# A change to a kernel

A Trainium2 kernel in Tile for eight cores. Each change is traced through the code before it is run; then its result is given, and at the end why.

## The reference

~~~python
import math
import jax, jax.numpy as jnp
from jax import lax
import numpy as np
D_MODEL = 1024
BATCH = 1
SEQ = 256
DEPTH = 1
DEC_BATCH = 1
DEC_SEQ = 2048
PAST_LEN = 128
EPS = 1e-6
POOL_WINDOWS = (2, 4, 8, 16)
POOL_GROUPS = len(POOL_WINDOWS)
POOL_WIDTH = D_MODEL
POOL_GDIM = POOL_WIDTH // POOL_GROUPS
FOUR_GROUPS = 4
FOUR_WIDTH = D_MODEL // 2
FOUR_GDIM = FOUR_WIDTH // FOUR_GROUPS
ATTN_HEADS = 4
ATTN_WIDTH = D_MODEL // 2
HEAD_DIM = ATTN_WIDTH // ATTN_HEADS
N_MEM = 256
N_BRANCH = 3
IN_SPLITS = (POOL_WIDTH, POOL_WIDTH, FOUR_WIDTH, FOUR_WIDTH, ATTN_WIDTH, ATTN_WIDTH, N_BRANCH * D_MODEL)
IN_WIDTH = sum(IN_SPLITS)
kernel_name = "gated_pool_fourier_memxattn_encoder"
def rmsnorm(x, g):
    xf = x.astype(jnp.float32)
    r = lax.rsqrt(jnp.mean(xf * xf, axis=-1, keepdims=True) + EPS)
    return (xf * r * g.astype(jnp.float32)).astype(x.dtype)
def split_cols(z):
    offs = np.cumsum(IN_SPLITS)[:-1]
    return jnp.split(z, offs, axis=-1)
def pool_mixer(u, w_grp, scale):
    B, S, _ = u.shape
    ug = u.reshape(B, S, POOL_GROUPS, POOL_GDIM).astype(jnp.float32)
    cs = jnp.concatenate([jnp.zeros((B, 1, POOL_GROUPS, POOL_GDIM), jnp.float32), jnp.cumsum(ug, axis=1)], axis=1)
    t = np.arange(S)
    outs = []
    for g, w in enumerate(POOL_WINDOWS):
        half = w // 2
        lo = np.clip(t - half, 0, S)
        hi = np.clip(t + half, 0, S)
        cnt = jnp.asarray((hi - lo).astype(np.float32))[None, :, None]
        csg = cs[:, :, g]
        win_sum = jnp.take(csg, jnp.asarray(hi), axis=1) - jnp.take(csg, jnp.asarray(lo), axis=1)
        outs.append(win_sum / cnt - ug[:, :, g])
    p = jnp.stack(outs, axis=2).astype(u.dtype)
    y = jnp.einsum('bsgc,gcd->bsgd', p, w_grp).reshape(B, S, POOL_WIDTH)
    return y * scale
def fourier_mixer(u, w_grp):
    B, S, _ = u.shape
    uh = u.reshape(B, S, FOUR_GROUPS, FOUR_GDIM).astype(jnp.float32)
    f = jnp.fft.fftn(uh, axes=(1, 3), norm='ortho').real.astype(u.dtype)
    return jnp.einsum('bsgc,gcd->bsgd', f, w_grp).reshape(B, S, FOUR_WIDTH)
def memory_xattn(q, mem_n, w_kv):
    B, S, _ = q.shape
    kv = mem_n @ w_kv
    k, v = jnp.split(kv, 2, axis=-1)
    qh = q.reshape(B, S, ATTN_HEADS, HEAD_DIM)
    kh = k.reshape(B, N_MEM, ATTN_HEADS, HEAD_DIM)
    vh = v.reshape(B, N_MEM, ATTN_HEADS, HEAD_DIM)
    s = jnp.einsum('bshd,bmhd->bhsm', qh, kh).astype(jnp.float32) * (1.0 / math.sqrt(HEAD_DIM))
    p = jax.nn.softmax(s, axis=-1).astype(vh.dtype)
    o = jnp.einsum('bhsm,bmhd->bshd', p, vh)
    return o.reshape(B, S, ATTN_WIDTH)
def trunk(x, mem, norm_in, norm_mem, w_in, w_pool_grp, pool_scale, w_four_grp, w_kv,
          w_pool_out, w_four_out, w_attn_out, b_gate, w_o, norm_f):
    for l in range(DEPTH):
        xn = rmsnorm(x, norm_in[l])
        mn = rmsnorm(mem, norm_mem[l])
        pv, pg, fv, fg, q, ag, mg = split_cols(xn @ w_in[l])
        ya = (pool_mixer(pv, w_pool_grp[l], pool_scale[l]) * jax.nn.silu(pg)) @ w_pool_out[l]
        yb = (fourier_mixer(fv, w_four_grp[l]) * jax.nn.silu(fg)) @ w_four_out[l]
        yc = (memory_xattn(q, mn, w_kv[l]) * jax.nn.silu(ag)) @ w_attn_out[l]
        ga, gb, gc = jnp.split(jax.nn.sigmoid(mg + b_gate[l]), N_BRANCH, axis=-1)
        merged = ga * ya + gb * yb + gc * yc
        x = x + merged @ w_o[l]
    return rmsnorm(x, norm_f)
def setup_float32(seed: int = 0) -> dict:
    key = jax.random.key(0)
    ks = jax.random.split(key, 20)
    f32 = jnp.float32
    nrm = lambda k, shp, s: jax.random.normal(k, shp, f32) * s
    return {
        'x_prompt': nrm(ks[0], (BATCH, SEQ, D_MODEL), 1.0),
        'x_sample': nrm(ks[1], (DEC_BATCH, DEC_SEQ, D_MODEL), 1.0),
        'mem_prompt': nrm(ks[2], (BATCH, N_MEM, D_MODEL), 1.0),
        'mem_sample': nrm(ks[3], (DEC_BATCH, N_MEM, D_MODEL), 1.0),
        'norm_in': 1.0 + nrm(ks[4], (DEPTH, D_MODEL), 0.05),
        'norm_mem': 1.0 + nrm(ks[5], (DEPTH, D_MODEL), 0.05),
        'w_in': nrm(ks[6], (DEPTH, D_MODEL, IN_WIDTH), D_MODEL ** -0.5),
        'w_pool_grp': nrm(ks[7], (DEPTH, POOL_GROUPS, POOL_GDIM, POOL_GDIM), POOL_GDIM ** -0.5),
        'pool_scale': 1.0 + nrm(ks[8], (DEPTH, POOL_WIDTH), 0.05),
        'w_four_grp': nrm(ks[9], (DEPTH, FOUR_GROUPS, FOUR_GDIM, FOUR_GDIM), FOUR_GDIM ** -0.5),
        'w_kv': nrm(ks[10], (DEPTH, D_MODEL, 2 * ATTN_WIDTH), D_MODEL ** -0.5),
        'w_pool_out': nrm(ks[11], (DEPTH, POOL_WIDTH, D_MODEL), POOL_WIDTH ** -0.5),
        'w_four_out': nrm(ks[12], (DEPTH, FOUR_WIDTH, D_MODEL), FOUR_WIDTH ** -0.5),
        'w_attn_out': nrm(ks[13], (DEPTH, ATTN_WIDTH, D_MODEL), ATTN_WIDTH ** -0.5),
        'b_gate': nrm(ks[14], (DEPTH, N_BRANCH * D_MODEL), 0.1),
        'w_o': nrm(ks[15], (DEPTH, D_MODEL, D_MODEL), D_MODEL ** -0.5),
        'norm_f': 1.0 + nrm(ks[16], (D_MODEL,), 0.05),
    }
def reference_float32(x_prompt, x_sample, mem_prompt, mem_sample, norm_in, norm_mem, w_in, w_pool_grp,
              pool_scale, w_four_grp, w_kv, w_pool_out, w_four_out, w_attn_out, b_gate, w_o, norm_f):
    y_prompt = trunk(x_prompt, mem_prompt, norm_in, norm_mem, w_in, w_pool_grp, pool_scale, w_four_grp,
                     w_kv, w_pool_out, w_four_out, w_attn_out, b_gate, w_o, norm_f)
    y_sample = trunk(x_sample, mem_sample, norm_in, norm_mem, w_in, w_pool_grp, pool_scale, w_four_grp,
                     w_kv, w_pool_out, w_four_out, w_attn_out, b_gate, w_o, norm_f)
    return (y_prompt, y_sample)
_drawn_inputs = setup_float32
def setup_float32(seed=0):
    import zlib
    import numpy as np
    out = dict(_drawn_inputs(seed))
    spreads = {}
    factors = {'norm_mem': 8.0, 'pool_scale': 4.466, 'b_gate': 4.364}
    for name, (base, spread) in spreads.items():
        noise = np.random.default_rng([zlib.crc32(name.encode()), seed]).standard_normal(out[name].shape)
        drawn = base * np.exp(spread * noise) if base else spread * noise
        out[name] = __import__('jax').numpy.asarray(drawn.astype(out[name].dtype))
    for name, factor in factors.items():
        out[name] = (out[name] * factor).astype(out[name].dtype)
    return out
def setup_inputs():
    return {k: jnp.asarray(v).astype(jnp.bfloat16) for k, v in setup_float32(0).items()}
def reference(**inputs):
    out = reference_float32(**{k: v.astype(jnp.float32) for k, v in inputs.items()})
    return jax.tree.map(lambda v: v.astype(jnp.bfloat16), out)
~~~

## The kernel

This version passes the check below.

~~~python
from contextlib import ExitStack
import numpy as np
import ml_dtypes
import concourse.bass as bass
from concourse import mybir
from concourse.expressions import smax, smin
from concourse.libnrt import PhysicalAddress, logical_to_physical_core_id
from concourse.replica_groups import get_dma_mask_from_physical
BF = mybir.dt.bfloat16
F32 = mybir.dt.float32
ALU = mybir.AluOpType
ACT = mybir.ActivationFunctionType
AX = mybir.AxisListType
GROUPS = [list(range(8))]
NP_BF = ml_dtypes.bfloat16
EPS = 1e-6
WIN = (2, 4, 8, 16)
CA, CP, CB = 0, 128, 160
NT = 288
def input_shard_spec():
    s = ("core_a", "core_b", "hbm")
    return {"mem_prompt": (None, s, None), "mem_sample": (None, s, None)}
def _selection_tables():
    out = np.zeros((8, 113, 81), np.float32)
    for r in range(8):
        row = {}
        for o, base in ((0, max(128 * r - 8, 0)), (32, min(1912 - 128 * r, 1904))):
            for s in range(2):
                for q in range(16):
                    row.setdefault(base + 128 * s + q, o + 16 * s + q)
        a, b = 128 * r, 1920 - 128 * r
        for c, t in enumerate([*range(a - 8, a), *range(a + 128, a + 136), *range(b - 8, b), *range(b + 128, b + 136)]):
            if 0 <= t < 2048:
                out[r, row[t], c] = 1
        base = min(max(32 * r - 8, 0), 208)
        for c in range(48):
            t = 32 * r - 8 + c
            if 0 <= t < 256:
                out[r, 64 + t - base, 32 + c] = 1
        out[r, 112 if r == 0 else row[b + 128], 80] = 1
    return out.astype(NP_BF)
def _pair_table():
    p = np.arange(128)
    return np.concatenate([(p[:, None] % n == p[None, :] % n).astype(np.float32) for n in (64, 32)], axis=1)
def _dft_tables():
    S = 2048
    sc = 0.5 / np.sqrt(S * 128.0)
    t = np.arange(1024)
    out = np.zeros((8, 128, 8, 2, 130), np.float32)
    alt = np.zeros((8, 1, 130), np.float32)
    for r in range(8):
        s = 128 * r + np.arange(129)
        ang = 2 * np.pi * ((t[:, None] * s[None, :]) % S) / S
        c, n = np.cos(ang) * sc, np.sin(ang) * sc
        c[0] = (s % 2 == 0) * sc
        n[0] = 0
        out[r, :, :, 0, :129] = c.reshape(8, 128, 129).transpose(1, 0, 2)
        out[r, :, :, 1, :129] = n.reshape(8, 128, 129).transpose(1, 0, 2)
        alt[r, 0, :129] = (s % 2 == 1) * sc
    SP = 256
    scp = 0.5 / np.sqrt(SP * 128.0)
    tp = np.zeros((8, 128, 2, 64), np.float32)
    R, q = np.meshgrid(np.arange(8), np.arange(16), indexing="ij")
    for r in range(8):
        s = 32 * r + np.arange(32)
        for i in range(2):
            tok = (32 * R + 16 * i + q).reshape(-1)
            ang = 2 * np.pi * ((tok[:, None] * s[None, :]) % SP) / SP
            tp[r, :, i, :32] = np.cos(ang) * scp
            tp[r, :, i, 32:] = np.sin(ang) * scp
    return out.astype(NP_BF), alt.astype(NP_BF), tp.astype(NP_BF)
def _channel_table():
    k = np.arange(128)
    ang = 2 * np.pi * ((k[:, None] * k[None, :]) % 128) / 128
    return np.concatenate([np.cos(ang), np.sin(ang)], axis=1).astype(NP_BF)
def _count_table():
    out = np.zeros((8, 4, NT), np.float32)
    for r in range(8):
        toks = [(CA, 128 * r + np.arange(128), 2048), (CP, 32 * r + np.arange(32), 256),
                (CB, 1920 - 128 * r + np.arange(128), 2048)]
        for g, w in enumerate(WIN):
            for c0, t, S in toks:
                cnt = np.clip(t + w // 2, 0, S) - np.clip(t - w // 2, 0, S)
                out[r, g, c0:c0 + len(t)] = 1.0 / cnt
    return out
def kernel(tc, ins, outs):
    nc = tc.nc
    PEe, DV, AC, PO, SY = nc.tensor, nc.vector, nc.scalar, nc.gpsimd, nc.sync
    ORDERED = {mybir.EngineType.PE, mybir.EngineType.Activation, mybir.EngineType.DVE}
    selt = nc.inline_tensor(_selection_tables(), name="c_sel")
    dft, alt, dftp = _dft_tables()
    dftt = nc.inline_tensor(dft, name="c_dft")
    altt = nc.inline_tensor(alt, name="c_alt")
    dftpt = nc.inline_tensor(dftp, name="c_dftp")
    chant = nc.inline_tensor(_channel_table(), name="c_chan")
    cntt = nc.inline_tensor(_count_table(), name="c_cnt")
    identt = nc.inline_tensor(np.eye(128, dtype=np.float32).astype(NP_BF), name="c_ident")
    pairt = nc.inline_tensor(_pair_table(), name="c_pair")
    xs_in, xp_in = ins["x_sample"], ins["x_prompt"]
    w_in = ins["w_in"]
    with ExitStack() as es:
        cst = es.enter_context(tc.sbuf_pool(name="cst", bufs=1))
        wr = es.enter_context(tc.sbuf_pool(name="wr", bufs=8))
        act = es.enter_context(tc.sbuf_pool(name="act", bufs=1))
        tmp = es.enter_context(tc.sbuf_pool(name="tmp", bufs=3))
        early_stack = ExitStack()
        ear = early_stack.enter_context(tc.sbuf_pool(name="early", bufs=1))
        psp = es.enter_context(tc.psum_pool(name="ps", bufs=8))
        def ps(dt=F32):
            return psp.tile([128, 512 if dt == F32 else 1024], dt, tag="ps", name="ps")
        def wslot():
            return wr.tile([128, 8, 512], BF, tag="w", name="w")
        def wtile(src, nk=8, after=None):
            t = wslot()
            v = t[:] if nk == 8 else t[:].rearrange("p k n -> p (k n)").rearrange("p (k n) -> p k n", k=nk)
            d = SY.dma_start(out=v, in_=src.rearrange("(k p) n -> p k n", p=128))
            if after is not None:
                tc.add_manual_dep(d.ins, after.ins.name, mybir.DependencyInfo(mybir.DependencyClass.Sync, mybir.DependencyReason.DATA),
                                  reason="load behind the exchange")
            return v
        def win(c, after=None):
            return wtile(w_in[0, :, c * 512:(c + 1) * 512], after=after)
        xA = ear.tile([128, 1024], BF, name="xA")
        xB = ear.tile([128, 1024], BF, name="xB")
        xH = ear.tile([113, 1024], BF, name="xH")
        xP = ear.tile([32, 1024], BF, name="xP")
        mem = ear.tile([64, 1024], BF, name="mem")
        sel = ear.tile([113, 81], BF, name="sel")
        ident = cst.tile([128, 128], BF, name="ident")
        vrow = ear.tile([48, 128], BF, name="vrow")
        epst = cst.tile([128, 1], F32, name="epst")
        warm = ear.tile([128, 512], BF, name="warm")
        sq0 = cst.tile([128, 1], F32, name="sq0")
        DV.memset(epst[:], EPS)
        DV.memset(warm[:], 0.0)
        eps4 = cst.tile([128, 1], F32, name="eps4")
        DV.memset(eps4[:], 4 * EPS)
        w_pg0 = wslot()
        v_pg0 = w_in[0, :, 1024:1536].rearrange("(k p) n -> p k n", p=128)
        pid = SY.partition_id()
        AC.dma_start(out=w_pg0[:, 0:2, :], in_=v_pg0[:, 0:2, :])
        apid = AC.partition_id()
        AC.dma_start(out=xP[:], in_=xp_in[0, bass.ds(apid * 32, 32), :])
        SY.dma_start(out=xA[:], in_=xs_in[0, bass.ds(pid * 128, 128), :])
        SY.dma_start(out=xB[:], in_=xs_in[0, bass.ds(1920 - pid * 128, 128), :])
        PO.dma_start(out=vrow[0:8, :], in_=ins["norm_in"][0, :].rearrange("(k p) -> k p", p=128))
        PO.dma_start(out=ident[:], in_=identt[:, :])
        AC.activation(sq0[:], epst[:], ACT.Sqrt)
        for k in (2, 5):
            SY.dma_start(out=w_pg0[:, k:k + 3, :], in_=v_pg0[:, k:k + 3, :])
        SY.dma_start(out=xH[64:112, :], in_=xp_in[0, bass.ds(smin(smax(pid * 32 - 8, 0), 208), 48), :])
        ab = smax(pid * 128 - 8, 0)
        bb = smin(1912 - pid * 128, 1904)
        for s in range(2):
            SY.dma_start(out=xH[16 * s:16 * s + 16, :], in_=xs_in[0, bass.ds(ab + 128 * s, 16), :])
            SY.dma_start(out=xH[32 + 16 * s:48 + 16 * s, :], in_=xs_in[0, bass.ds(bb + 128 * s, 16), :])
        PO.dma_start(out=xH[112:113, :], in_=xs_in[0, 1024:1025, :])
        SY.dma_start(out=sel[:], in_=selt[bass.ds(pid, 1), :, :].rearrange("o p c -> (o p) c"))
        for nm, a, b in (("norm_mem", 8, 16), ("pool_scale", 16, 24), ("b_gate", 24, 48)):
            PO.dma_start(out=vrow[a:b, :], in_=ins[nm][0, :].rearrange("(k p) -> k p", p=128))
        SY.dma_start(out=mem[0:32, :], in_=ins["mem_prompt"][0, :, :])
        SY.dma_start(out=mem[32:64, :], in_=ins["mem_sample"][0, :, :])
        w_pg = [w_pg0, win(3)]
        w_q = win(6)
        w_ag = win(7)
        w_pv = [win(0), win(1)]
        cnt = ear.tile([128, 4, NT], F32, name="cnt")
        SY.dma_start(out=cnt[:], in_=cntt[bass.ds(pid, 1), :, :].rearrange("o g t -> (o g t)").partition_broadcast(128))
        w_k = wtile(ins["w_kv"][0, :, 0:512])
        w_v = wtile(ins["w_kv"][0, :, 512:1024])
        w_fv = win(4)
        w_fg = win(5)
        wg = ear.tile([128, 4, 2, 256], BF, name="wg")
        SY.dma_start(out=wg[:], in_=ins["w_pool_grp"][0].rearrange("g (i p) d -> p g i d", p=128))
        wfg = ear.tile([128, 4, 128], BF, name="wfg")
        SY.dma_start(out=wfg[:], in_=ins["w_four_grp"][0].rearrange("g p d -> p g d"))
        chan = ear.tile([128, 256], BF, name="chan")
        SY.dma_start(out=chan[:], in_=chant[:, :])
        DT = ear.tile([128, 8, 2, 130], BF, name="DT")
        SY.dma_start(out=DT[:], in_=dftt[bass.ds(pid, 1)].rearrange("o p r k s -> (o p) r k s"))
        AT = ear.tile([1, 130], BF, name="AT")
        SY.dma_start(out=AT[:], in_=altt[bass.ds(pid, 1)].rearrange("o p s -> (o p) s"))
        TP = ear.tile([128, 2, 64], BF, name="TP")
        SY.dma_start(out=TP[:], in_=dftpt[bass.ds(pid, 1)].rearrange("o p i s -> (o p) i s"))
        startup = tc.manual_schedule(engines=ORDERED)
        startup.__enter__()
        wps, vps = ps(), ps()
        for i in range(14):
            if i == 12:
                PEe.matmul(vps[:, 0:8], lhsT=vrow[0:8, :], rhs=ident[0:8, 0:8], start=True, stop=True)
            PEe.matmul(wps[:], lhsT=warm[:, 0:128], rhs=warm[:], start=True, stop=True)
        def square_sums(src, T, nm, n=512):
            qa, r = (ear.tile([T, 1], F32, name=f"q{i}{nm}") for i in range(2))
            ja = tmp.tile([128, 1024], BF, tag="ja", name="ja", bufs=3)
            if n:
                AC.activation(ja[0:T, 0:n], src[:, 0:n], ACT.Square, scale=1.0 / 32, accum_out=qa[:])
            if n == 1024:
                return qa, None, r
            qb = ear.tile([T, 1], F32, name=f"q2{nm}")
            DV.scalar_tensor_tensor(ja[0:T, n:1024], src[:, n:1024], 1.0 / 1024, src[:, n:1024], op0=ALU.mult, op1=ALU.mult,
                                    accum_out=qb[:])
            if n == 0:
                return qb, None, r
            DV.tensor_scalar(qb[:], qb[:], EPS, None, op0=ALU.add)
            return qa, qb, r
        def root(q, T):
            AC.activation(q[2][:], q[0][:], ACT.Sqrt, bias=(epst[0:T, :] if q[1] is None else q[1][:]))
        def scale_rows(src, q):
            DV.reciprocal(q[2][:], q[2][:])
            DV.tensor_scalar(src[:], src[:], q[2][:], None, op0=ALU.mult)
        vec = cst.tile([128, 8], F32, name="vec")
        xt = act.tile([128, 8, NT], BF, name="xt")
        xh = ear.tile([128, 8, 82], BF, name="xh")
        xs = ear.tile([128, 8, 336], BF, name="xs")
        def transposes(src, d, n):
            ts = []
            for h in range(2):
                t = ps()
                for kk in range(4):
                    k = 4 * h + kk
                    PEe.matmul(t[:, kk * n:(kk + 1) * n], lhsT=src[:, k * 128:(k + 1) * 128], rhs=d, start=True, stop=True)
                ts.append(t[:, 0:4 * n].rearrange("p (k c) -> p k c", k=4))
            return ts
        qA = square_sums(xA, 128, "A")
        qP = square_sums(xP, 32, "P", n=1024)
        qB = square_sums(xB, 128, "B", n=256)
        root(qA, 128)
        root(qP, 32)
        root(qB, 128)
        DV.reciprocal(qA[2][:], qA[2][:])
        DV.reciprocal(qP[2][:], qP[2][:])
        DV.tensor_scalar(xA[:], xA[:], qA[2][:], None, op0=ALU.mult)
        AC.activation(xP[:, 0:512], xP[:, 0:512], ACT.Copy, scale=qP[2][:])
        DV.tensor_copy(vec[:], vps[:, 0:8])
        scale_rows(xB, qB)
        DV.tensor_scalar(xP[:, 512:1024], xP[:, 512:1024], qP[2][:], None, op0=ALU.mult)
        tk = [ps() for _ in range(8)]
        for src, n, c0 in ((xA, 128, CA), (xB, 128, CB), (xP, 32, CP)):
            for k in range(8):
                PEe.matmul(tk[k][:, c0:c0 + n], lhsT=src[:, k * 128:(k + 1) * 128], rhs=ident[0:n, 0:n], start=True, stop=True)
        for k in range(8):
            if k % 2 == 0:
                AC.activation(xt[:, k, :], tk[k][:, 0:NT], ACT.Copy, scale=vec[:, k:k + 1])
            else:
                DV.tensor_scalar(xt[:, k, :], tk[k][:, 0:NT], vec[:, k:k + 1], None, op0=ALU.mult)
        qH = square_sums(xH, 113, "H", n=1024)
        root(qH, 113)
        qM = square_sums(mem, 64, "M", n=1024)
        root(qM, 64)
        scale_rows(xH, qH)
        def halos():
            for h, t in enumerate(transposes(xH, sel[:], 81)):
                DV.tensor_tensor(xh[:, 4 * h:4 * h + 4, 0:81], t, vec[:, 4 * h:4 * h + 4].unsqueeze(2).to_broadcast([128, 4, 81]), op=ALU.mult)
        fp = ear.tile([128, 2, 8, 128], BF, name="fp")
        def fold(i, op):
            DV.tensor_tensor(fp[:, i, :, 1:128], xt[:, :, CA + 1:CA + 128], xt[:, :, CB + 127:CB:-1], op=op)
            DV.tensor_tensor(fp[:, i, :, 0:1], xt[:, :, CA:CA + 1], xh[:, :, 80:81], op=op)
        def segment(s, c0):
            DV.tensor_copy(xs[:, :, 144 * s + 8:144 * s + 136], xt[:, :, c0:c0 + 128])
            DV.tensor_copy(xs[:, :, 144 * s:144 * s + 8], xh[:, :, 16 * s:16 * s + 8])
            DV.tensor_copy(xs[:, :, 144 * s + 136:144 * s + 144], xh[:, :, 16 * s + 8:16 * s + 16])
        fills = [None, None, halos, lambda: scale_rows(mem, qM), lambda: DV.tensor_copy(xs[:, :, 288:336], xh[:, :, 32:80]),
                 lambda: segment(0, CA), lambda: segment(1, CB), lambda: fold(0, ALU.add), None, lambda: fold(1, ALU.subtract)]
        def proj(w, m):
            t = ps()
            for k in range(8):
                PEe.matmul(t[:, 0:NT], lhsT=w[:, k, m * 128:(m + 1) * 128], rhs=xt[:, k, :], start=k == 0, stop=k == 7)
            return t
        def silu2(dst, t):
            th = tmp.tile([128, NT], F32, tag="th", name="th")
            AC.activation(th[:], t[:, 0:NT], ACT.Tanh, scale=0.5)
            DV.scalar_tensor_tensor(dst, th[:], 1.0, t[:, 0:NT], op0=ALU.add, op1=ALU.mult)
        spg = act.tile([128, 8, NT], BF, name="spg")
        for c in range(8):
            silu2(spg[:, c, :], proj(w_pg[c // 4], c % 4))
            if fills[c]:
                fills[c]()
        qT = act.tile([128, 4, NT], BF, name="qT")
        for h in range(4):
            AC.mul(qT[:, h, :], proj(w_q, h)[:, 0:NT], float(128 ** -0.5))
        sag = act.tile([128, 4, NT], BF, name="sag")
        for h in range(4):
            silu2(sag[:, h, :], proj(w_ag, h))
            if h == 0:
                fills[9]()
        startup.__exit__(None, None, None)
        Us = ear.tile([128, 2, 512], BF, name="Us")
        Up = ear.tile([32, 512], BF, name="Up")
        pp = act.tile([128, 8, NT], BF, name="pp")
        vecm = cst.tile([128, 48], F32, name="vecm")
        mnT = ear.tile([128, 8, 64], BF, name="mnT")
        Ks = ear.tile([128, 256], BF, name="Ks")
        Vs = ear.tile([64, 512], BF, name="Vs")
        def fourier_u():
            for i in range(2):
                t = ps()
                for k in range(8):
                    PEe.matmul(t[:], lhsT=fp[:, i, k, :], rhs=w_fv[:, k, :], start=k == 0, stop=k == 7)
                last = AC.copy(Us[:, i, :], t[:])
            return last
        def fourier_up():
            t = ps()
            for k in range(8):
                for h in range(4):
                    PEe.matmul(t[h * 32:(h + 1) * 32, 0:128], lhsT=xt[:, k, CP:CP + 32], rhs=w_fv[:, k, h * 128:(h + 1) * 128],
                               start=k == 0, stop=k == 7, tile_position=(0, h * 32))
            for h in range(4):
                AC.copy(Up[:, h * 128:(h + 1) * 128], t[h * 32:(h + 1) * 32, 0:128])
        def pool(g):
            hw = WIN[g] // 2
            o, W = 8 - hw, 336 - 17 + 2 * hw
            u = tmp.tile([128, 2, 336], BF, tag="pu", name="pu", bufs=2)
            for i in range(2):
                c = 2 * g + i
                t = ps()
                for k in range(8):
                    PEe.matmul(t[:, 0:W], lhsT=w_pv[c // 4][:, k, (c % 4) * 128:(c % 4 + 1) * 128], rhs=xs[:, k, o:o + W], start=k == 0, stop=k == 7)
                AC.copy(u[:, i, 0:W], t[:, 0:W])
            a, L, st = u, W, 1
            for lv in range(g + 1):
                b = tmp.tile([128, 2, 336], BF, tag=f"pa{lv % 2}", name="pa", bufs=2)
                L -= st
                DV.tensor_tensor(b[:, :, 0:L], a[:, :, 0:L], a[:, :, st:st + L], op=ALU.add)
                a, st = b, st * 2
            d = tmp.tile([128, 2, NT], BF, tag="pd", name="pd", bufs=2)
            for c0, s0, n in ((CA, 8, 128), (CB, 152, 128), (CP, 296, 32)):
                DV.tensor_tensor(d[:, :, c0:c0 + n], a[:, :, s0 - 8:s0 - 8 + n],
                                 cnt[:, g, c0:c0 + n].unsqueeze(1).to_broadcast([128, 2, n]), op=ALU.mult)
                (DV if g == 3 else PO).tensor_tensor(pp[:, 2 * g:2 * g + 2, c0:c0 + n], d[:, :, c0:c0 + n], u[:, :, s0 - o:s0 - o + n], op=ALU.subtract)
        def mem_rows():
            vps2 = ps()
            PEe.matmul(vps2[:, 0:48], lhsT=vrow[:], rhs=ident[0:48, 0:48], start=True, stop=True)
            DV.tensor_copy(vecm[:, 8:16], vps2[:, 8:16])
            DV.tensor_scalar(vecm[:, 16:48], vps2[:, 16:48], 0.5, None, op0=ALU.mult)
            t = ps()
            for k in range(8):
                PEe.matmul(t[:, k * 64:(k + 1) * 64], lhsT=mem[:, k * 128:(k + 1) * 128], rhs=ident[0:64, 0:64], start=True, stop=True)
            DV.tensor_tensor(mnT[:], t[:].rearrange("p (k m) -> p k m", k=8),
                             vecm[:, 8:16].unsqueeze(2).to_broadcast([128, 8, 64]), op=ALU.mult)
        def kv():
            t = ps()
            for h in range(4):
                for k in range(8):
                    PEe.matmul(t[:, h * 64:(h + 1) * 64], lhsT=w_k[:, k, h * 128:(h + 1) * 128], rhs=mnT[:, k, :], start=k == 0, stop=k == 7)
            AC.copy(Ks[:], t[:, 0:256])
            t = ps()
            for k in range(8):
                for h in range(2):
                    PEe.matmul(t[h * 64:(h + 1) * 64, 0:256], lhsT=mnT[:, k, :], rhs=w_v[:, k, h * 256:(h + 1) * 256],
                               start=k == 0, stop=k == 7, tile_position=(0, h * 64))
            for h in range(2):
                last = AC.mul(Vs[:, h * 256:(h + 1) * 256], t[h * 64:(h + 1) * 64, 0:256], 0.5)
            return last
        Uall = ear.tile([128, 8, 1024], BF, name="Uall")
        Upall = ear.tile([128, 2, 512], BF, name="Upall")
        Kall = ear.tile([128, 8, 256], BF, name="Kall")
        Vall = ear.tile([128, 4, 512], BF, name="Vall")
        with tc.collective(replica_groups=GROUPS, shared_outs=[Uall[:], Upall[:], Kall[:], Vall[:]], sems=4) as cc:
            mem_rows()
            for g in range(4):
                pool(g)
            w_mg = [win(8, after=kv())]
            i2 = cc.remote_dma_broadcast_einops(Kall[:], Ks[:], remote_sem=cc.sems[2], repeat="R p c -> S p R c")
            i3 = cc.remote_dma_broadcast_einops(Vall[:], Vs[:], remote_sem=cc.sems[3], repeat="R (i p) c -> S (R p) i c", sizes={"i": 4})
            us = fourier_u()
            fourier_up()
            i0 = cc.remote_dma_broadcast_einops(Uall[:], Us[:].rearrange("p i c -> p (i c)"), remote_sem=cc.sems[0], repeat="R p c -> S p R c")
            i1 = cc.remote_dma_broadcast_einops(Upall[:], Up[:], remote_sem=cc.sems[1], repeat="R (i p) c -> S (R p) i c", sizes={"i": 2})
            w_mg += [win(9 + i, after=us) for i in range(5)]
            cc.wait_inc(cc.sems[2], i2, acquire=[Kall[:]])
            cc.wait_inc(cc.sems[3], i3, acquire=[Vall[:]])
            cc.wait_inc(cc.sems[0], i0, acquire=[Uall[:]])
            cc.wait_inc(cc.sems[1], i1, acquire=[Upall[:]])
        sfg = act.tile([128, 4, NT], BF, name="sfg")
        za, zb, zc = spg, sfg, sag
        CW = act.tile([128, 3, 4, 128], BF, name="CW")
        G = act.tile([128, 8, 3, NT], BF, name="G")
        def job_za(c):
            g, d2 = c // 2, c % 2
            t = ps()
            for i in range(2):
                PEe.matmul(t[:, 0:NT], lhsT=wg[:, g, i, d2 * 128:(d2 + 1) * 128], rhs=pp[:, 2 * g + i, :], start=i == 0, stop=i == 1)
            DV.scalar_tensor_tensor(za[:, c, :], t[:, 0:NT], vecm[:, 16 + c:17 + c], spg[:, c, :], op0=ALU.mult, op1=ALU.mult)
        Kv = Kall[:].rearrange("p r (h m) -> p r h m", h=4)
        blocks = ((CA, 128, 2), (CB, 128, 2), (CP, 32, 0))
        PN, PT = {}, {}
        def job_s(n):
            bi, hp = n // 2, n % 2
            c0, T, i0 = blocks[bi]
            t = ps()
            for hh in range(2):
                PEe.matmul(t[0:T, hh * 256:(hh + 1) * 256], lhsT=qT[:, hp * 2 + hh, c0:c0 + T],
                           rhs=Kv[:, :, hp * 2 + hh, i0 * 16:i0 * 16 + 32].rearrange("p r (i m) -> p i r m", i=2), start=True, stop=True)
            nm = tmp.tile([128, 2], F32, tag="nm", name="nm")
            DV.tensor_reduce(nm[0:T, :], t[0:T, :].rearrange("p (h m) -> p h m", h=2), axis=AX.X, op=ALU.max, negate=True)
            pe = tmp.tile([128, 2, 256], BF, tag="pe", name="pe")
            rs = tmp.tile([128, 2], F32, tag="rs", name="rs")
            for hh in range(2):
                AC.activation(pe[0:T, hh, :], t[0:T, hh * 256:(hh + 1) * 256], ACT.Exp, bias=nm[0:T, hh:hh + 1],
                              accum_out=rs[0:T, hh:hh + 1])
            DV.reciprocal(rs[0:T, :], rs[0:T, :])
            for hh in range(2):
                DV.tensor_scalar(pe[0:T, hh, :], pe[0:T, hh, :], rs[0:T, hh:hh + 1], None, op0=ALU.mult)
            PN[n] = pe
        def job_t(n):
            bi, hp = n // 2, n % 2
            T = blocks[bi][1]
            tt = ps(BF)
            for a in range(4):
                PEe.transpose(tt[:, a * T:(a + 1) * T], PN[n][0:T, a // 2, (a % 2) * 128:(a % 2 + 1) * 128], ident[0:T, 0:T])
            pt = act.tile([128, 4, T], BF, name=f"pt{n}")
            AC.copy(pt[:], tt[:, 0:4 * T].rearrange("p (a t) -> p a t", a=4))
            PT[bi, hp] = pt
        def job_pv(h):
            t = ps()
            for bi, (c0, T, i0) in enumerate(blocks):
                for i in range(2):
                    PEe.matmul(t[:, c0:c0 + T], lhsT=Vall[:, i0 + i, h * 128:(h + 1) * 128], rhs=PT[bi, h // 2][:, (h % 2) * 2 + i, :],
                               start=i == 0, stop=i == 1)
            DV.tensor_tensor(zc[:, h, :], t[:, 0:NT], sag[:, h, :], op=ALU.mult)
        def job_cw():
            for i in range(2):
                t = ps()
                for g in range(4):
                    PEe.matmul(t[:, g * 128:(g + 1) * 128], lhsT=chan[:, i * 128:(i + 1) * 128], rhs=wfg[:, g, :], start=True, stop=True)
                tv = t[:].rearrange("p (g d) -> p g d", g=4)
                AC.copy(CW[:, i, :, :], tv)
                if i == 1:
                    AC.mul(CW[:, 2, :, :], tv, -1.0)
        Uv = Uall[:].rearrange("p r (i c) -> p r i c", i=2)
        PQ = {}
        def job_d(g):
            gs = slice(g * 128, (g + 1) * 128)
            t = ps()
            for i in range(2):
                for R in range(8):
                    PEe.matmul(t[:, i * 130:i * 130 + 129], lhsT=Uv[:, R, i, gs], rhs=DT[:, R, i, 0:129], start=R == 0, stop=R == 7 and i == 1)
                if i == 0:
                    PEe.matmul(t[:, 0:129], lhsT=Uv[0:1, 0, 1, gs], rhs=AT[0:1, 0:129], start=False, stop=True)
            for i in range(2):
                PEe.matmul(t[:, 260:324], lhsT=Upall[:, i, gs], rhs=TP[:, i, :], start=i == 0, stop=i == 1)
            pq = tmp.tile([128, 324], BF, tag="pq", name="pq", bufs=2)
            AC.copy(pq[:, 0:129], t[:, 0:129])
            AC.copy(pq[:, 130:259], t[:, 130:259])
            AC.copy(pq[:, 260:324], t[:, 260:324])
            PQ[g] = pq
        def job_ch(g):
            pq, y = PQ[g], ps()
            for c0, n, w, a, b in ((CA, 128, 2, slice(0, 128), slice(130, 258)), (CP, 32, 2, slice(260, 292), slice(292, 324)),
                                   (CB, 128, 1, slice(128, 0, -1), slice(258, 130, -1))):
                PEe.matmul(y[:, c0:c0 + n], lhsT=CW[:, 0, g, :], rhs=pq[:, a], start=True, stop=False)
                PEe.matmul(y[:, c0:c0 + n], lhsT=CW[:, w, g, :], rhs=pq[:, b], start=False, stop=True)
            DV.tensor_tensor(zb[:, g, :], y[:, 0:NT], sfg[:, g, :], op=ALU.mult)
        def main_g(i):
            br, j = i // 8, i % 8
            t = proj(w_mg[br * 2 + j // 4], j % 4)
            AC.activation(G[:, j, br, :], t[:, 0:NT], ACT.Tanh, scale=0.5, bias=vecm[:, 24 + i:25 + i])
        mains = [lambda h=h: silu2(sfg[:, h, :], proj(w_fg, h)) for h in range(4)]
        mains += [lambda i=i: main_g(i) for i in range(24)]
        Z, S_, T_, V_, D_, C_ = ([(f, i) for i in range(n)] for f, n in
                                 ((job_za, 8), (job_s, 6), (job_t, 6), (job_pv, 4), (job_d, 4), (job_ch, 4)))
        jobs = [(lambda _: job_cw(), 0), Z[0], Z[1], S_[0], S_[1], S_[2], T_[0], S_[3], T_[1], S_[4], T_[2], S_[5], T_[3],
                D_[0], T_[4], D_[1], T_[5], C_[0], V_[0], D_[2], C_[1], V_[1], D_[3], C_[2], V_[2], Z[2], C_[3], V_[3],
                Z[3], Z[4], Z[5], Z[6], Z[7]]
        jobs = [jobs[0:2]] + [[x] for x in jobs[2:21]] + [jobs[21 + 2 * i:23 + 2 * i] for i in range(6)]
        for n, m in enumerate(mains):
            m()
            for f, i in jobs[n] if n < len(jobs) else ():
                f(i)
        tc.keep_in_program_order(AC.activation(sq0[:], epst[:], ACT.Sqrt))
        early_stack.close()
        lat = es.enter_context(tc.sbuf_pool(name="late", bufs=1, reuse_waits="tile"))
        w_po = [wtile(ins["w_pool_out"][0, :, h * 512:(h + 1) * 512]) for h in range(2)]
        w_fo = wtile(ins["w_four_out"][0], nk=4)
        w_ao = wtile(ins["w_attn_out"][0], nk=4)
        w_o = [wtile(ins["w_o"][0, :, h * 512:(h + 1) * 512]) for h in range(2)]
        units = {"A0": (CA, 64, 2, 0), "A1": (CA + 64, 64, 2, 64), "P": (CP, 32, 4, 0), "B0": (CB, 64, 2, 1920),
                 "B1": (CB + 64, 32, 4, 1984), "B2": (CB + 96, 32, 4, 2016)}
        rows = {nm: pid * 32 if nm == "P" else u[3] + pid * (-128 if nm[0] == "B" else 128) for nm, u in units.items()}
        xr, land = {}, {}
        nf = lat.tile([128, 512], BF, name="nf")
        nfp = lat.tile([128, 256], BF, name="nfp")
        id2 = lat.tile([128, 128], BF, name="id2")
        DV.tensor_scalar(id2[:], ident[:], 2.0, None, op0=ALU.mult)
        pair = lat.tile([128, 256], F32, name="pair")
        SY.dma_start(out=pair[:], in_=pairt[:, :])
        for h in range(2):
            SY.dma_start(out=nf[h * 64:(h + 1) * 64, :], in_=ins["norm_f"][h * 512:(h + 1) * 512].partition_broadcast(64))
        for h in range(4):
            SY.dma_start(out=nfp[h * 32:(h + 1) * 32, :], in_=ins["norm_f"][h * 256:(h + 1) * 256].partition_broadcast(32))
        for nm, (c0, T, nh, u0) in units.items():
            W = 1024 // nh
            src = (xp_in if nm == "P" else xs_in)[0, bass.ds(rows[nm], T), :]
            xr[nm] = lat.tile([128, W], BF, name="xr" + nm)
            for h in range(nh):
                SY.dma_start(out=xr[nm][h * T:(h + 1) * T, :], in_=src[:, h * W:(h + 1) * W])
        mT = lat.tile([128, 8, NT], BF, name="mT")
        for i, nms in enumerate((("A0", "A1"), ("B0", "P", "B1"), ("B2",))):
            lt, p0 = lat.tile([128, 8, 1024], BF, name=f"land{i}"), 0
            for nm in nms:
                land[nm] = lt[p0:p0 + units[nm][1], :, :]
                p0 += units[nm][1]
        out_p, out_s = outs[0], outs[1]
        is0 = pid == 0
        def outproj(c0, T, js, add=DV):
            jn = 2 if T == 64 else 1
            for j in js:
                t = ps()
                for jj in range(jn):
                    jc = j + jj
                    o = jj * 3 * T
                    ja = slice((jc % 4) * 128, (jc % 4 + 1) * 128)
                    jf = slice(jc * 128, (jc + 1) * 128)
                    for k in range(8):
                        PEe.matmul(t[:, o:o + T], lhsT=w_po[jc // 4][:, k, ja], rhs=za[:, k, c0:c0 + T], start=k == 0, stop=k == 7)
                    for k in range(4):
                        PEe.matmul(t[:, o + T:o + 2 * T], lhsT=w_fo[:, k, jf], rhs=zb[:, k, c0:c0 + T], start=k == 0, stop=k == 3)
                    for k in range(4):
                        PEe.matmul(t[:, o + 2 * T:o + 3 * T], lhsT=w_ao[:, k, jf], rhs=zc[:, k, c0:c0 + T], start=k == 0, stop=k == 3)
                t3 = tmp.tile([128, 480], BF, tag="t3", name="t3")
                t3v = t3[:, 0:jn * 3 * T].rearrange("p (j b t) -> p j b t", j=jn, b=3)
                DV.scalar_tensor_tensor(t3v, G[:, j:j + jn, :, c0:c0 + T], 1.0,
                                        t[:, 0:jn * 3 * T].rearrange("p (j b t) -> p j b t", j=jn, b=3), op0=ALU.add, op1=ALU.mult)
                s = tmp.tile([128, 160], BF, tag="s3", name="s3")
                sv = s[:, 0:jn * T].rearrange("p (j t) -> p j t", j=jn)
                add.tensor_tensor(sv, t3v[:, :, 0, :], t3v[:, :, 1, :], op=ALU.add)
                add.tensor_tensor(mT[:, j:j + jn, c0:c0 + T], sv, t3v[:, :, 2, :], op=ALU.add)
        def final_mm(nms):
            ts = {nm: ps() for nm in nms}
            for nm in nms:
                if nm[0] != "B":
                    continue
                W = 1024 // units[nm][2]
                PEe.matmul(ts[nm][:, 0:W], lhsT=id2[:], rhs=xr[nm][:], start=True, stop=False)
            for ks, ns in ((range(6), nms), *((range(6, 8), [nm]) for nm in nms)):
                for nm in ns:
                    c0, T, nh, _ = units[nm]
                    W = 1024 // nh
                    for k in ks:
                        for h in range(nh):
                            a = h * W
                            PEe.matmul(ts[nm][h * T:(h + 1) * T, 0:W], lhsT=mT[:, k, c0:c0 + T], rhs=w_o[a // 512][:, k, a % 512:a % 512 + W],
                                       start=k == 0 and nm not in "B0B1B2", stop=k == 7, tile_position=(0, h * T))
            for nm in nms:
                W = 1024 // units[nm][2]
                jk = tmp.tile([128, 1024], BF, tag="ja", name="ja", bufs=3)
                qq = lat.tile([128, 1], F32, name="qq" + nm)
                y = ts[nm]
                if nm[0] != "B":
                    y = lat.tile([128, 512], F32, tag="y", name="y", bufs=3)
                    DV.scalar_tensor_tensor(y[:, 0:W], xr[nm][:], 2.0, ts[nm][:, 0:W], op0=ALU.mult, op1=ALU.add)
                AC.activation(jk[:, 0:W], y[:, 0:W], ACT.Square, scale=1.0 / 64, accum_out=qq[:])
                Y[nm] = y, qq
        Y = {}
        def final_norm(nm):
            nh = units[nm][2]
            y, qq = Y[nm]
            t2 = ps()
            PEe.matmul(t2[:, 0:1], lhsT=pair[:, 0:128] if nh == 2 else pair[:, 128:256], rhs=qq[:], start=True, stop=True)
            r = lat.tile([128, 1], F32, name="rf" + nm)
            AC.activation(r[:], t2[:, 0:1], ACT.Sqrt, bias=eps4[:], scale=4.0)
            DV.reciprocal(r[:], r[:])
            o = lat.tile([128, 1024 // nh], BF, name="o" + nm)
            DV.scalar_tensor_tensor(o[:], y[:, 0:1024 // nh], r[:], (nf if nh == 2 else nfp)[:], op0=ALU.mult, op1=ALU.mult)
            return o
        def slot(nm, r):
            return 7 - r if nm[0] == "B" else r
        OWN = ("B1", "B2")
        def deliver(cc, sent, landed):
            for arm in tc.SwitchCoreId([mybir.EngineType.Pool], n=128):
                rank = arm.logical % 8
                first = arm.logical - rank
                root = PhysicalAddress.from_phys(logical_to_physical_core_id(first, arm.node_id_4), node_id=arm.node_id_4)
                if rank:
                    mask = get_dma_mask_from_physical(arm.pa.phys, root.phys)
                    for sem, nm, o in sent:
                        c0, T, nh, u0 = units[nm]
                        W = 1024 // nh
                        pieces = [([o[h * T:(h + 1) * T, :]],
                                   [bass.Dst(land[nm][:, slot(nm, rank), h * W:(h + 1) * W], rid=root.rid, pnc=root.pnc, write_sem=sem.sem)])
                                  for h in range(nh)]
                        cc.remote_dma_fused([bass.RemoteDMATransfer(dma_engine_mask=mask, pieces=pieces)])
                else:
                    if sent:
                        cc.wait_entry_barrier(synchronizes=[land[nm] for _, nm, _ in sent])
                    n = sum(bin(get_dma_mask_from_physical(logical_to_physical_core_id(first + q, arm.node_id_4), root.phys)).count("1")
                            for q in range(1, 8))
                    for sem, nm, o in landed:
                        cc.wait_inc(sem, n, acquire=[land[nm]])
            for sem, nm, o in landed:
                c0, T, nh, u0 = units[nm]
                if nm == "P":
                    d = out_p[0].rearrange("(r p) c -> p r c", p=32)
                else:
                    d = out_s[0, 1024 * (u0 // 1024):1024 * (u0 // 1024) + 1024, :].rearrange("(r p) c -> p r c", p=128)[u0 % 128:u0 % 128 + T]
                W = 1024 // nh
                if nm in OWN:
                    SY.dma_start(out=d, in_=land[nm], cond=is0)
                else:
                    for h in range(nh):
                        SY.dma_start(out=d[:, slot(nm, 0), h * W:(h + 1) * W], in_=o[h * T:(h + 1) * T, :], cond=is0)
                    peers = slice(0, 7) if nm[0] == "B" else slice(1, 8)
                    SY.dma_start(out=d[:, peers, :], in_=land[nm][:, peers, :], cond=is0)
        with tc.collective(replica_groups=GROUPS, shared_outs=[land[nm] for nm in units], sems=6) as cc:
            sem = dict(zip(units, cc.sems))
            def out_(nm):
                return sem[nm], nm, final_norm(nm)
            with tc.manual_schedule(engines=ORDERED):
                outproj(CA, 160, range(8))
                outproj(CB, 64, (0,))
                final_mm(["A0"])
                final_mm(["A1"])
                final_mm(["P"])
                sA0 = out_("A0")
                deliver(cc, [sA0], [sA0])
                outproj(CB, 64, (2,))
                sA1 = out_("A1")
                deliver(cc, [sA1], [sA1])
                sP = out_("P")
                deliver(cc, [sP], [sP])
                outproj(CB, 64, (4, 6))
                outproj(CB + 64, 64, (0,))
                final_mm(["B0"])
                outproj(CB + 64, 64, (2,))
                sB0 = out_("B0")
                outproj(CB + 64, 64, (4,))
                deliver(cc, [sB0], [sB0])
                outproj(CB + 64, 64, (6,))
                final_mm(["B1", "B2"])
                sB1, sB2 = out_("B1"), out_("B2")
                for (_, nm, o), copy in ((sB1, AC.copy), (sB2, DV.tensor_copy)):
                    for h in range(4):
                        copy(land[nm][:, slot(nm, 0), h * 256:(h + 1) * 256], o[h * 32:(h + 1) * 32, :])
                deliver(cc, [sB1, sB2], [sB1])
                deliver(cc, [], [sB2])
~~~

## The check

Each version is built for the chip and then run in the instruction-level simulator with its race detector on. The run must end, and the outputs must be finite and agree with the reference within bounds. A version can fail by a data race, a semaphore race, a deadlock, NaN or inf, wrong values, a read of memory that it has not written, or a refusal by the build. The simulator fills memory that was never written with NaN and refuses most reads of bytes that still belong to an earlier tile. Tile gives a tile its slot at its first write; tiles of one tag take their slots in the order in which the code first writes them, while other ready work may be reordered; a deadlock over slots is found when the kernel is built.

## Change 1, to the kernel above

~~~diff
--- before.py
+++ after.py
@@ -223,21 +223,22 @@
             return ts
         qA = square_sums(xA, 128, "A")
         qP = square_sums(xP, 32, "P", n=1024)
-        qB = square_sums(xB, 128, "B", n=256)
         root(qA, 128)
         root(qP, 32)
+        qB = square_sums(xB, 128, "B", n=256)
         root(qB, 128)
         DV.reciprocal(qA[2][:], qA[2][:])
         DV.reciprocal(qP[2][:], qP[2][:])
         DV.tensor_scalar(xA[:], xA[:], qA[2][:], None, op0=ALU.mult)
         AC.activation(xP[:, 0:512], xP[:, 0:512], ACT.Copy, scale=qP[2][:])
         DV.tensor_copy(vec[:], vps[:, 0:8])
+        DV.tensor_scalar(xP[:, 512:1024], xP[:, 512:1024], qP[2][:], None, op0=ALU.mult)
         scale_rows(xB, qB)
-        DV.tensor_scalar(xP[:, 512:1024], xP[:, 512:1024], qP[2][:], None, op0=ALU.mult)
         tk = [ps() for _ in range(8)]
-        for src, n, c0 in ((xA, 128, CA), (xB, 128, CB), (xP, 32, CP)):
+        for part in (((xA, 128, CA),), ((xP, 32, CP),), ((xB, 128, CB),)):
             for k in range(8):
-                PEe.matmul(tk[k][:, c0:c0 + n], lhsT=src[:, k * 128:(k + 1) * 128], rhs=ident[0:n, 0:n], start=True, stop=True)
+                for src, n, c0 in part:
+                    PEe.matmul(tk[k][:, c0:c0 + n], lhsT=src[:, k * 128:(k + 1) * 128], rhs=ident[0:n, 0:n], start=True, stop=True)
         for k in range(8):
             if k % 2 == 0:
                 AC.activation(xt[:, k, :], tk[k][:, 0:NT], ACT.Copy, scale=vec[:, k:k + 1])
@@ -384,38 +385,43 @@
         Kv = Kall[:].rearrange("p r (h m) -> p r h m", h=4)
         blocks = ((CA, 128, 2), (CB, 128, 2), (CP, 32, 0))
         PN, PT = {}, {}
+        def softmax(t, nh):
+            nm = tmp.tile([128, 2], F32, tag="nm", name="nm")
+            DV.tensor_reduce(nm[:, 0:nh], t[:, 0:nh * 256].rearrange("p (h m) -> p h m", h=nh), axis=AX.X, op=ALU.max, negate=True)
+            pe = tmp.tile([128, 2, 256], BF, tag="pe", name="pe")
+            rs = tmp.tile([128, 2], F32, tag="rs", name="rs")
+            for hh in range(nh):
+                AC.activation(pe[:, hh, :], t[:, hh * 256:(hh + 1) * 256], ACT.Exp, bias=nm[:, hh:hh + 1], accum_out=rs[:, hh:hh + 1])
+            DV.reciprocal(rs[:, 0:nh], rs[:, 0:nh])
+            for hh in range(nh):
+                DV.tensor_scalar(pe[:, hh, :], pe[:, hh, :], rs[:, hh:hh + 1], None, op0=ALU.mult)
+            return pe
         def job_s(n):
             bi, hp = n // 2, n % 2
             c0, T, i0 = blocks[bi]
             t = ps()
-            for hh in range(2):
-                PEe.matmul(t[0:T, hh * 256:(hh + 1) * 256], lhsT=qT[:, hp * 2 + hh, c0:c0 + T],
-                           rhs=Kv[:, :, hp * 2 + hh, i0 * 16:i0 * 16 + 32].rearrange("p r (i m) -> p i r m", i=2), start=True, stop=True)
-            nm = tmp.tile([128, 2], F32, tag="nm", name="nm")
-            DV.tensor_reduce(nm[0:T, :], t[0:T, :].rearrange("p (h m) -> p h m", h=2), axis=AX.X, op=ALU.max, negate=True)
-            pe = tmp.tile([128, 2, 256], BF, tag="pe", name="pe")
-            rs = tmp.tile([128, 2], F32, tag="rs", name="rs")
-            for hh in range(2):
-                AC.activation(pe[0:T, hh, :], t[0:T, hh * 256:(hh + 1) * 256], ACT.Exp, bias=nm[0:T, hh:hh + 1],
-                              accum_out=rs[0:T, hh:hh + 1])
-            DV.reciprocal(rs[0:T, :], rs[0:T, :])
-            for hh in range(2):
-                DV.tensor_scalar(pe[0:T, hh, :], pe[0:T, hh, :], rs[0:T, hh:hh + 1], None, op0=ALU.mult)
-            PN[n] = pe
+            nh = 2 if T == 128 else 4
+            for hh in range(nh):
+                h = hp * 2 + hh
+                keys = Kv[:, :, h, i0 * 16:i0 * 16 + 32].rearrange("p r (i m) -> p i r m", i=2)
+                if T == 128:
+                    PEe.matmul(t[:, hh * 256:(hh + 1) * 256], lhsT=qT[:, h, c0:c0 + T], rhs=keys, start=True, stop=True)
+                else:
+                    PEe.matmul(t[h * 32:(h + 1) * 32, 0:256], lhsT=qT[:, h, c0:c0 + T], rhs=keys, start=True, stop=True, tile_position=(0, h * 32))
+            PN[n] = softmax(t, 2 if T == 128 else 1)
         def job_t(n):
-            bi, hp = n // 2, n % 2
-            T = blocks[bi][1]
+            nh = 2 if n < 4 else 1
             tt = ps(BF)
-            for a in range(4):
-                PEe.transpose(tt[:, a * T:(a + 1) * T], PN[n][0:T, a // 2, (a % 2) * 128:(a % 2 + 1) * 128], ident[0:T, 0:T])
-            pt = act.tile([128, 4, T], BF, name=f"pt{n}")
-            AC.copy(pt[:], tt[:, 0:4 * T].rearrange("p (a t) -> p a t", a=4))
-            PT[bi, hp] = pt
+            for a in range(2 * nh):
+                PEe.transpose(tt[:, a * 128:(a + 1) * 128], PN[n][:, a // 2, (a % 2) * 128:(a % 2 + 1) * 128], ident[:])
+            pt = act.tile([128, 2 * nh, 128], BF, name=f"pt{n}")
+            AC.copy(pt[:], tt[:, 0:256 * nh].rearrange("p (a t) -> p a t", a=2 * nh))
+            PT[n] = pt
         def job_pv(h):
             t = ps()
             for bi, (c0, T, i0) in enumerate(blocks):
                 for i in range(2):
-                    PEe.matmul(t[:, c0:c0 + T], lhsT=Vall[:, i0 + i, h * 128:(h + 1) * 128], rhs=PT[bi, h // 2][:, (h % 2) * 2 + i, :],
+                    PEe.matmul(t[:, c0:c0 + T], lhsT=Vall[:, i0 + i, h * 128:(h + 1) * 128], rhs=PT[2 * bi + h // 2][:, (h % 2) * 2 + i, :] if T == 128 else PT[4][:, i, h * 32:(h + 1) * 32],
                                start=i == 0, stop=i == 1)
             DV.tensor_tensor(zc[:, h, :], t[:, 0:NT], sag[:, h, :], op=ALU.mult)
         def job_cw():
@@ -458,11 +464,11 @@
         mains = [lambda h=h: silu2(sfg[:, h, :], proj(w_fg, h)) for h in range(4)]
         mains += [lambda i=i: main_g(i) for i in range(24)]
         Z, S_, T_, V_, D_, C_ = ([(f, i) for i in range(n)] for f, n in
-                                 ((job_za, 8), (job_s, 6), (job_t, 6), (job_pv, 4), (job_d, 4), (job_ch, 4)))
-        jobs = [(lambda _: job_cw(), 0), Z[0], Z[1], S_[0], S_[1], S_[2], T_[0], S_[3], T_[1], S_[4], T_[2], S_[5], T_[3],
-                D_[0], T_[4], D_[1], T_[5], C_[0], V_[0], D_[2], C_[1], V_[1], D_[3], C_[2], V_[2], Z[2], C_[3], V_[3],
-                Z[3], Z[4], Z[5], Z[6], Z[7]]
-        jobs = [jobs[0:2]] + [[x] for x in jobs[2:21]] + [jobs[21 + 2 * i:23 + 2 * i] for i in range(6)]
+                                 ((job_za, 8), (job_s, 5), (job_t, 5), (job_pv, 4), (job_d, 4), (job_ch, 4)))
+        jobs = [[(lambda _: job_cw(), 0)], [Z[0]], [Z[1]], [S_[0]], [S_[1]], [S_[2]], [T_[0]], [S_[3]], [T_[1]], [S_[4]], [T_[2]], [T_[3]],
+                [D_[0]], [T_[4]], [D_[1]], [Z[2]], [C_[0]], [V_[0]], [D_[2]], [C_[1]], [V_[1]], [D_[3], C_[2]], [V_[2]], [C_[3]], [V_[3]],
+                [Z[3], Z[4]], [Z[5], Z[6]], [Z[7]]]
+        assert len(jobs) == len(mains)
         for n, m in enumerate(mains):
             m()
             for f, i in jobs[n] if n < len(jobs) else ():
@@ -525,10 +531,11 @@
                 sv = s[:, 0:jn * T].rearrange("p (j t) -> p j t", j=jn)
                 add.tensor_tensor(sv, t3v[:, :, 0, :], t3v[:, :, 1, :], op=ALU.add)
                 add.tensor_tensor(mT[:, j:j + jn, c0:c0 + T], sv, t3v[:, :, 2, :], op=ALU.add)
+        OWN = ("B1", "B2")
         def final_mm(nms):
             ts = {nm: ps() for nm in nms}
             for nm in nms:
-                if nm[0] != "B":
+                if nm not in OWN:
                     continue
                 W = 1024 // units[nm][2]
                 PEe.matmul(ts[nm][:, 0:W], lhsT=id2[:], rhs=xr[nm][:], start=True, stop=False)
@@ -540,16 +547,19 @@
                         for h in range(nh):
                             a = h * W
                             PEe.matmul(ts[nm][h * T:(h + 1) * T, 0:W], lhsT=mT[:, k, c0:c0 + T], rhs=w_o[a // 512][:, k, a % 512:a % 512 + W],
-                                       start=k == 0 and nm not in "B0B1B2", stop=k == 7, tile_position=(0, h * T))
+                                       start=k == 0 and nm not in OWN, stop=k == 7, tile_position=(0, h * T))
             for nm in nms:
                 W = 1024 // units[nm][2]
                 jk = tmp.tile([128, 1024], BF, tag="ja", name="ja", bufs=3)
                 qq = lat.tile([128, 1], F32, name="qq" + nm)
                 y = ts[nm]
-                if nm[0] != "B":
-                    y = lat.tile([128, 512], F32, tag="y", name="y", bufs=3)
+                y = lat.tile([128, 512], F32, tag="y", name="y", bufs=3)
+                if nm in OWN:
+                    AC.activation(jk[:, 0:W], ts[nm][:, 0:W], ACT.Square, scale=1.0 / 64, accum_out=qq[:])
+                    DV.tensor_tensor(y[:, 0:W], ts[nm][:, 0:W], nfp[:], op=ALU.mult)
+                else:
                     DV.scalar_tensor_tensor(y[:, 0:W], xr[nm][:], 2.0, ts[nm][:, 0:W], op0=ALU.mult, op1=ALU.add)
-                AC.activation(jk[:, 0:W], y[:, 0:W], ACT.Square, scale=1.0 / 64, accum_out=qq[:])
+                    AC.activation(jk[:, 0:W], y[:, 0:W], ACT.Square, scale=1.0 / 64, accum_out=qq[:])
                 Y[nm] = y, qq
         Y = {}
         def final_norm(nm):
@@ -561,11 +571,13 @@
             AC.activation(r[:], t2[:, 0:1], ACT.Sqrt, bias=eps4[:], scale=4.0)
             DV.reciprocal(r[:], r[:])
             o = lat.tile([128, 1024 // nh], BF, name="o" + nm)
-            DV.scalar_tensor_tensor(o[:], y[:, 0:1024 // nh], r[:], (nf if nh == 2 else nfp)[:], op0=ALU.mult, op1=ALU.mult)
+            if nm in OWN:
+                DV.tensor_scalar(o[:], y[:, 0:1024 // nh], r[:], None, op0=ALU.mult)
+            else:
+                DV.scalar_tensor_tensor(o[:], y[:, 0:1024 // nh], r[:], (nf if nh == 2 else nfp)[:], op0=ALU.mult, op1=ALU.mult)
             return o
         def slot(nm, r):
             return 7 - r if nm[0] == "B" else r
-        OWN = ("B1", "B2")
         def deliver(cc, sent, landed):
             for arm in tc.SwitchCoreId([mybir.EngineType.Pool], n=128):
                 rank = arm.logical % 8
~~~

### Trace

1. Hunks in order.
 - Startup: `qB = square_sums(xB, ...)` moves behind `root(qA)` and `root(qP)`. The xP upper-half scaling moves ahead of `scale_rows(xB, qB)`. The `tk` matmuls run A, P, B instead of A, B, P. Touched: tags `ja` and `ps`, and eight PSUM banks.
 - Softmax: a helper `softmax(t, nh)` appears. The prompt block becomes one job with four heads stacked on 32-partition groups. Touched: tags `pe`, `nm`, `rs`, `ps`, names `pt0`..`pt4`, and the keys of `PT`.
 - Job list: five S and five T jobs, 28 explicit entries and an assert.
 - `OWN` moves up; `final_mm` and `final_norm` treat B0 like A0, while B1 and B2 get a premultiplied `y`. Touched: tag `y` (bufs=3), `nfp`, `nf`, `id2`.

2. Startup order, with PE, ACT and DVE each held to program order.
 - ACT: Square A, Square P, Sqrt A, Sqrt P, Square B, Sqrt B, then Copy of `xP[:, 0:512]`.
 - DVE: the A product and its EPS add, the B product and its add, reciprocal A, reciprocal P, scale xA, `vec` copy, scale `xP[:, 512:1024]`, then reciprocal and scale of xB.
 - Can they wait on each other in a circle? Sqrt A waits for the A add, first on DVE. Reciprocal A waits for Sqrt A, which needs only earlier DVE work. Sqrt B waits for the B add, which waits only for its input. Reciprocal B is last and Sqrt B is by then reachable. No cycle.
 - `ja` is first written in the order A, P, B, three slots, as before; H takes the first slot once A's two writers are done.

3. PSUM slots for `tk`. `wps` and `vps` hold two of eight, so `tk[0]`..`tk[5]` start at once. `tk[6]` needs `wps`, free after the fourteenth warm matmul. `tk[7]` needs `vps`, freed by `DV.tensor_copy(vec[:], vps[:, 0:8])`. That copy sits behind the xA scaling and waits for no `tk` matmul, and the first part still writes only A columns for k = 0..7. The wait is met.

4. Do the reordered `tk` writes damage each other? Each bank gets three matmuls, at columns 0:128, 128:160, 160:288, all `start=True`. The Trainium skill's PSUM page says a starting matmul clears the written bits of the bank's region but not the data, and nothing accumulates here afterwards. Columns written for A stay. All NT = 288 columns of 128 partitions are written before `xt` reads them. `part` holds one triple, so `for src, n, c0 in part` runs once per k; P uses `ident[0:32, 0:32]`, K = 32.

5. `job_s` for n = 0: bi = 0, hp = 0, nh = 2, heads 0 and 1, `t[:, 0:256]` and `t[:, 256:512]`; n = 3 gives bi = 1, hp = 1, heads 2 and 3. For n = 4: bi = 2, hp = 0, T = 32, i0 = 0, nh = 4, h = 0..3. Head h writes `t[h * 32:(h + 1) * 32, 0:256]` at tile position (0, 32h): lhsT is 128 by 32 and the output's start partition equals the column position, as required. Four `start=True` matmuls share one bank; does the second wipe the first? The zero region is bank times quadrant, each head has its own quadrant, and each is a single matmul. The data remain, and the four heads fill all 128 partitions.

6. `softmax(t, 1)` reads `t[:, 0:256]`, fully written in step 5. `nm[:, 0:1]`, `pe[:, 0, :]` and `rs[:, 0:1]` are written before use. `pe[:, 1, :]` stays unwritten; is it read? `job_t(4)` has nh = 1, so a = 0, 1 and `a // 2` is 0 in both. It is not read. DVE and ACT operands are at most one PSUM input each, and a row's max and sum are per partition, thus per (head, token).

7. `job_t`: for n = 0, four 128-column bf16 transposes fill 512 columns of a 1024-column bank; for n = 4, two fill 256. The copy reads `0:256 * nh`, exactly those. Unit step and even length match the 2-byte transpose rule. `pt4` is [key, i, 32h + token]. `pt4` grows from 256 to 512 bytes per partition and `pt5` (256) vanishes, so the `act` total stays equal.

8. `job_pv` for h = 3: bi = 0 reads `PT[1][:, 2 + i, :]`, bi = 1 reads `PT[3][:, 2 + i, :]`, both head 3 (hp = 1, second head). The prompt reads `PT[4][:, i, 96:128]`, head 3's tokens. For h = 0: `PT[0]`, `PT[2]`, `PT[4][:, i, 0:32]`. Key order i, then r, m matches the rows of `Vall`, since `keys` is still rearranged to `p i r m`. Three accumulation groups share a bank in turn, each closed before the next starts.

9. Job list count: 12 entries through `[T_[3]]`, 13 from `[D_[0]]` through `[V_[3]]`, 3 more: 28. `mains` is 4 + 24 = 28, so the assert holds. Producers: V_[0] at index 17 follows T0 (6), T2 (10) and T4 (13); V_[2] at 22 follows T1 (8) and T3 (11). All eight Z, four D and four C are present.

10. Slots of rotating tags. `pe` has three: S3 (7) follows T0 (6), S4 (9) follows T1 (8). `pq` has two: D2 (18) follows C0 (16), D3 precedes C2 but follows C1 (19). C0 needs `sfg` from mains 0..3 and `CW` from job 0. No slot waits on a reader placed later than its writer.

11. `final_mm`. For B0, the `id2` matmul is skipped and `start` is now k == 0 in both halves, at partitions 0 and 64: separate quadrants, so neither half clears the other. The residual returns through `xr * 2.0 + ts`, width 512, same factor. B1 and B2 keep `id2` with `start=True` over 128 partitions, then accumulate. `y` for them is `ts * nfp`: `nfp` holds 256 channels per 32-row group, matching nh = 4. The Square still reads raw `ts`, so the norm excludes the gain. `final_norm` multiplies by r once, no second gain.

12. Could ACT Square and the DVE product collide on the `ts` bank? The two engines read the same bank and quadrants, which is a hardware collision if simultaneous. Tile tracks same-bank pairs of two engines and serializes them, so a wait stands between.

13. Tag `y`, three slots, now six tiles: A0, A1, P, B0, B1, B2. B0's slot comes from A0, read last by `out_("A0")`; B1's from A1 and B2's from P, both normed before `final_mm(["B0"])`. These reads precede the new writes on DVE's program order, so the fixed schedule cannot lock. PSUM tile B0 is freed earlier than before.

14. `OWN` is defined ahead of both functions and of `deliver`; `deliver` and its semaphores are otherwise untouched, and `o` keeps its shape.

15. Weighing: every suspicion closes. The riskiest new access is the stacked prompt softmax reading all 128 partitions, closed by the four writes `t[h * 32:(h + 1) * 32, 0:256]`. Next is the `y` rotation, closed by the norms that precede B0. The forecast is a pass.

Verdict before the run: it passes the check (chance of passing: 92 in 100).

### Result

The version passed the check.

## Why change 1 passed

A near version gave wrong values:

~~~text
AssertionError: relative error 2.993109e-01 > 2e-2
assert 0.2993109424166792 < 0.02
~~~

From that version to this one:

~~~diff
--- before.py
+++ after.py
@@ -236,5 +236,5 @@
         scale_rows(xB, qB)
         tk = [ps() for _ in range(8)]
-        for part in (((xA, 128, CA),), ((xP, 32, CP), (xB, 128, CB))):
+        for part in (((xA, 128, CA),), ((xP, 32, CP),), ((xB, 128, CB),)):
             for k in range(8):
                 for src, n, c0 in part:
@@ -468,5 +468,6 @@
         jobs = [[(lambda _: job_cw(), 0)], [Z[0]], [Z[1]], [S_[0]], [S_[1]], [S_[2]], [T_[0]], [S_[3]], [T_[1]], [S_[4]], [T_[2]], [T_[3]],
                 [D_[0]], [T_[4]], [D_[1]], [Z[2]], [C_[0]], [V_[0]], [D_[2]], [C_[1]], [V_[1]], [D_[3], C_[2]], [V_[2]], [C_[3]], [V_[3]],
-                [Z[3]], [Z[4]], [Z[5]], [Z[6]], [Z[7]]]
+                [Z[3], Z[4]], [Z[5], Z[6]], [Z[7]]]
+        assert len(jobs) == len(mains)
         for n, m in enumerate(mains):
             m()
~~~

The easiest place to break was the rewritten `jobs` list. For each entry of `mains` the loop runs `f(i)` under `for f, i in jobs[n] if n < len(jobs) else ():`, and `mains` has 4 + 24 = 28 entries, so any later list entry is dropped silently. The version that passed has 12 + 13 + 3 = 28 lists. Its last row, `[Z[3], Z[4]], [Z[5], Z[6]], [Z[7]]]`, fits every job, and `assert len(jobs) == len(mains)` guards it at build time.

The near version ended with `[Z[3]], [Z[4]], [Z[5]], [Z[6]], [Z[7]]`: 12 + 13 + 5 = 30 lists. Indices 28 and 29, Z[6] and Z[7], never ran. Because `za, zb, zc = spg, sfg, sag`, `za[:, 6, :]` and `za[:, 7, :]` still held the doubled gates that `silu2` wrote. `outproj` therefore read written, finite bytes that lacked the pool product and the `vecm` scale. That fits the message, a relative error of 2.993109e-01 and no unwritten read.

The rule is in the code: `mains` alone bounds the loop. The message names no lines; the link to Z[6] and Z[7] rests on the count. Besides the assert, the one other differing line, `for part in ...`, only groups the P and B matmuls differently within the same banks and columns.

The trace in hindsight. Step 9 decided it: 12 + 13 + 3 entries against 4 + 24 mains, with all eight Z jobs inside; the recount agrees. It closed the very fault of the near version, though the last step ranked the stacked softmax as riskiest. Steps 5 to 8 hold on recount: the four heads cover 128 partitions, and `pt4` grows by the 256 bytes that `pt5` gives up. The simulator pass settles, for the simulator, the startup order, the stacked softmax, the `y` rotation and the B0 residual path. On a chip: not run.

To carry over. When a list of jobs is rewritten and a loop over another list consumes it, count both: jobs past the end of the list that is looped over vanish silently, and if the output tile aliases an input already written, the loss appears only as wrong values.
